# A change to a kernel

A Trainium2 kernel in raw Bass. Each change is traced through the code before it is run; then its result is given, and at the end why.

## The inputs

From the reference program:

~~~python
D_MODEL = 1024
BATCH = 1
SEQ = 1024
DEPTH = 1
CHUNK = 64
RET_HEADS = 8
RET_DQK = 64
RET_DV = 128
SB_HEADS = 8
SB_DH = 64
SB_BLOCK = 128
D_FF = 4 * D_MODEL
ROPE_BASE = 10000.0
EPS = 1e-6
RET_QK = RET_HEADS * RET_DQK
RET_V = RET_HEADS * RET_DV
SB_W = SB_HEADS * SB_DH
IN_SPLITS = (RET_QK, RET_QK, RET_V, RET_V, SB_W, SB_W, SB_W, D_MODEL, D_MODEL)
D_IN = 2 * RET_QK + 2 * RET_V + 3 * SB_W + 2 * D_MODEL
kernel_name = "hybrid_retention_stickbreaking_block"
_drawn_inputs = setup_inputs
def setup_inputs(seed: int = 0) -> dict:
    key = jax.random.key(seed)
    ks = jax.random.split(key, 18)
    nrm = jax.random.normal
    f32 = jnp.float32
    x = nrm(ks[0], (BATCH, SEQ, D_MODEL), f32)
    c = nrm(ks[1], (BATCH, D_MODEL), f32)
    offset = jax.random.randint(ks[2], (BATCH, 1), 0, 256, dtype=jnp.int32) * CHUNK
    positions = (offset + jnp.arange(SEQ, dtype=jnp.int32)[None, :]).astype(jnp.int32)
    ada_w = nrm(ks[3], (DEPTH, D_MODEL, 6 * D_MODEL), f32) * D_MODEL ** -0.5
    ada_b = 0.01 * nrm(ks[4], (DEPTH, 6 * D_MODEL), f32)
    pre_mix_g = 1.0 + 0.02 * nrm(ks[5], (DEPTH, D_MODEL), f32)
    post_mix_g = 1.0 + 0.02 * nrm(ks[6], (DEPTH, D_MODEL), f32)
    pre_ffn_g = 1.0 + 0.02 * nrm(ks[7], (DEPTH, D_MODEL), f32)
    post_ffn_g = 1.0 + 0.02 * nrm(ks[8], (DEPTH, D_MODEL), f32)
    w_in = nrm(ks[9], (DEPTH, D_MODEL, D_IN), f32) * D_MODEL ** -0.5
    ret_gn_g = 1.0 + 0.02 * nrm(ks[10], (DEPTH, RET_V), f32)
    w_ret_branch = nrm(ks[11], (DEPTH, RET_V, D_MODEL), f32) * RET_V ** -0.5
    w_sb_branch = nrm(ks[12], (DEPTH, SB_W, D_MODEL), f32) * SB_W ** -0.5
    w_out = nrm(ks[13], (DEPTH, D_MODEL, D_MODEL), f32) * D_MODEL ** -0.5
    w_ff1 = nrm(ks[14], (DEPTH, D_MODEL, D_FF), f32) * D_MODEL ** -0.5
    w_ff2 = nrm(ks[15], (DEPTH, D_FF, D_MODEL), f32) * D_FF ** -0.5
    return {"x": x, "c": c, "positions": positions, "ada_w": ada_w, "ada_b": ada_b,
            "pre_mix_g": pre_mix_g, "post_mix_g": post_mix_g, "pre_ffn_g": pre_ffn_g,
            "post_ffn_g": post_ffn_g, "w_in": w_in, "ret_gn_g": ret_gn_g,
            "w_ret_branch": w_ret_branch, "w_sb_branch": w_sb_branch, "w_out": w_out,
            "w_ff1": w_ff1, "w_ff2": w_ff2}
def setup_inputs(seed=0):
    import zlib
    import numpy as np
    out = dict(_drawn_inputs(seed))
    spreads = {}
    factors = {'ada_b': 3.199,
     'pre_mix_g': 3.441,
     'post_mix_g': 4.805,
     'pre_ffn_g': 53.121,
     'post_ffn_g': 81.11,
     'ret_gn_g': 60.729}
    for name, (base, spread) in spreads.items():
        noise = np.random.default_rng([zlib.crc32(name.encode()), seed]).standard_normal(out[name].shape)
        drawn = base * np.exp(spread * noise) if base else spread * noise
        out[name] = __import__('jax').numpy.asarray(drawn.astype(out[name].dtype))
    for name, factor in factors.items():
        out[name] = (out[name] * factor).astype(out[name].dtype)
    return out
~~~

## The kernel

This version passes the check below. Parts that the changes do not touch are left out, as marked.

~~~python
import math
from contextlib import ExitStack
import numpy as np
import concourse.bass as bass
from concourse import mybir
P = 128
D = 1024
S = 1024
T = S // P
KC = D // P
HALF = 512
CHUNK = 64
RET_HEADS, RET_DK, RET_DV = 8, 64, 128
SB_DH = 64
EPS = 1e-6
IN_SPLITS = (512, 512, 1024, 1024, 512, 512, 512, D, D)
PIECE = 2048
RAW = PIECE // 2
STICK_G, STICK_TILES = 2, 16
GATE_G, GATE_TILES = 2, 16
RET_G, RET_TILES = 4, 20
MERGE_G, MERGE_TILES = 4, 8
OUT_G, OUT_TILES = 8, 4
FF_G, FF_TILES = 8, 36
FF_UNITS, FF_PRODS, FF_EVS = 11, 7, 32
PC_STICK = 0
PC_GATE = PC_STICK + 3 * STICK_G
PC_RET = PC_GATE + 3 * GATE_G
PC_MERGE = PC_RET + 3 * RET_G
PC_OUT = PC_MERGE + 2 * MERGE_G
PC_FF = PC_OUT + OUT_G
PIECES = PC_FF + 4 * FF_G
TL_STICK = 1
TL_GATE = TL_STICK + STICK_G * STICK_TILES
TL_RET = TL_GATE + GATE_G * GATE_TILES
TL_MERGE = TL_RET + RET_G * RET_TILES
TL_OUT = TL_MERGE + MERGE_G * MERGE_TILES
TL_FF = TL_OUT + OUT_G * OUT_TILES
EA_STICK = 0
EA_GATE = EA_STICK + 16 * STICK_G
EA_RET = EA_GATE + 8 * GATE_G
EA_MERGE = EA_RET + 8 * RET_G
EA_OUT = EA_MERGE + 4 * MERGE_G
EA_FF = EA_OUT + OUT_TILES * OUT_G
EV_GATE = 0
EV_RET = EV_GATE + 8 * GATE_G
EV_MERGE = EV_RET + 12 * RET_G
ADA_V = 8
RAW_STICK = 0
RAW_STICK_IT = 6
RAW_GATE = RAW_STICK + STICK_G * RAW_STICK_IT
RAW_RET = RAW_GATE + 6 * GATE_G
RAW_MERGE = RAW_RET + 6 * RET_G
RAW_OUT = RAW_MERGE + 4 * MERGE_G
RAW_FF = RAW_OUT + 2 * OUT_G
C_C, C_PREMIX, C_PREFFN, C_ADAB, C_GN = 0, 8, 16, 24, 72
C_KDEC, C_ROW2, C_ROW, C_CHUNK, C_FREQ, C_END = 80, 88, 96, 104, 108, 140
MIX = [(c, slice(0, S)) for c in range(6)] + [(c, slice(th * HALF, (th + 1) * HALF)) for th in range(2) for c in (6, 7)]
UNITS = tuple(u for i in range(T) for u in ([(i, 0, i + 1, True)] if i < 4 else [(i, i - 3, i + 1, True), (i, 0, i - 3, False)]))
N_UNITS = len(UNITS)
ALL_UNITS = 4 * N_UNITS
FIRST_UNIT = tuple(k for k, u in enumerate(UNITS) if u[3])
LAST_UNIT = tuple(k for k, u in enumerate(UNITS) if u[1] == 0)
STICK_TILE = ([("q", 0, 0), ("k", 0, 0)] +
# ... lines 65 to 68 left out
TILE_AT = {t: n for n, t in enumerate(STICK_TILE)}
SLOT_FREE = {TILE_AT["k", 0, 1]: 2, TILE_AT["v", 0, 7]: 3, TILE_AT["k", 1, 1]: 4, TILE_AT["k", 2, 1]: 5, TILE_AT["v", 1, 7]: 6, TILE_AT["k", 3, 1]: 7}
LOW_AFTER = tuple(sum(t[0] in "qk" for t in STICK_TILE[:n]) for n in range(len(STICK_TILE) + 1))
STICK_BESIDE = {
# ... lines 73 to 80 left out
CHUNKS_AFTER = {1: (8, 9, 10), 2: (11, 12, 13), 3: (14, 15)}
ADA_PE = (2, 10)
ADA_RING = 3
ADA_ORDER = (1, 0, 2, 4, 3, 5)
TT = ((0, 0), (1, 0), (0, 1), (1, 1))
P1, P4, P6, P5, P7, P3, P2 = range(7)
P_FSLOT = (0, 1, 2, 0, 1, 2, 0)
P_WSLOT = (0, 1, 2, 3, 0, 1, 2)
H_ORDER = ((0, 0), (0, 1), (1, 0), (1, 1), (2, 0), (2, 1), (3, 1), (3, 0))
H_TOKENS = tuple((c, th) for th in range(2) for c in range(4))
C_FREE = (28 - FF_TILES, 32 - FF_TILES, 0, 24 - FF_TILES)
W_FREE = (2, 4, 6, 8, 12, 16, 20)
W_FREE_TOKENS = (5, 6, 7, 8, 12, 16, 20)
F_FREE = (0, 28 - FF_TILES, 32 - FF_TILES, 12, 16, 20, 24)
E_P1, E_P4, E_P6, E_P5, E_P7, E_P3, E_P2 = 0, 4, 8, 12, 16, 24, 28
class Steps:
    def __init__(self, eng, sem):
        self.eng, self.sem, self.n, self.add = eng, sem, 0, None
    def __call__(self, instruction):
        self.n += 1
        instruction.then_inc(self.sem, 1)
        self.eng.wait_ge(self.sem, self.n if self.add is None else self.add + self.n)
    def enter(self, it, per):
        self.add, self.first, self.per = it * per, self.n, per
    def leave(self, turns):
        assert self.n - self.first == self.per, (self.n - self.first, self.per)
        self.n, self.add = self.first + turns * self.per, None
def build_block(nc, x, wstream, ada, ada_rows, smalls, pos, ident, maskd, dprime, adab, postg, out, m1_dram, mods, x2_dram):
    f32, f32r, bf16, i32 = mybir.dt.float32, mybir.dt.float32r, mybir.dt.bfloat16, mybir.dt.int32
    ALU, ACT = mybir.AluOpType, mybir.ActivationFunctionType
    ds = bass.ds
    ctx = ExitStack()
    with ctx:
        def sem(name):
            return ctx.enter_context(nc.semaphore(name))
        def sb(name, shape, dt, c=ctx):
            return c.enter_context(nc.sbuf_tensor(name, shape, dt))
# ... lines 118 to 158 left out
        with ExitStack() as c:
# ... lines 160 to 167 left out
            uu = sb("uu", [P, 2, 2, HALF + 8], f32, c)
            id_b = sb("id_b", [P, P], bf16, c)
            msk_b = sb("msk_b", [P, P], bf16, c)
            ada_r = sb("ada_r", [P, ADA_RING, RAW], f32, c)
        with ExitStack() as c:
# ... lines 173 to 206 left out
        def halves(ap):
            return ap.rearrange("p (a n) -> p a n", a=2)
        gT = qkT[:, :, :].rearrange("p (h a) n -> p h (a n)", h=2)
        ps = ctx.enter_context(nc.psum_tensor("ps", [P, 8, HALF], f32))
# ... lines 211 to 215 left out
        def chunk_bank(u):
            return ps[:, 2 + u % 6 if u < 8 else 4 + (u - 8) % 3, :]
        def x_slot(i):
            return xs[:, (i + 4) % T, :]
        def ada_bank(v, hv):
            return px[0:1, (0, 2, 0, 0)[v] + hv, :]
        def qk_bank(t):
            return ps[:, (6, 7, 0, 1, 2, 3, 6, 7)[t], 0:256]
        def tile_bank(n):
            return ps[:, n, :] if n < 2 else ps[:, 3, :] if n % 2 == 0 else ps[:, 7, :]
        def z_bank(x, w):
            return ps[:, x % 3, 0:w]
        smalls_in, masks_in, n1_recip, x_rows_in, c_ready = sem("smalls_in"), sem("masks_in"), sem("n1_recip"), [sem(f"x_rows_in{n}") for n in range(6)], sem("c_ready")
# ... lines 229 to 231 left out
        gemm_done = sem("gemm_done")
        ev_act, ev_dve = sem("ev_act"), sem("ev_dve")
# ... lines 234 to 239 left out
        ada_in = [sem(f"ada_in{n}") for n in range(ADA_V + 1)]
        qk_low, ada_half = sem("qk_low"), sem("ada_half")
        z_done, sg_done, scan_done, a_done = sem("z_done"), sem("sg_done"), sem("scan_done"), sem("a_done")
        at_tr, at_ready, av_done = sem("at_tr"), sem("at_ready"), sem("av_done")
        sbt_ready, sbt_split, pad_set = sem("sbt_ready"), sem("sbt_split"), sem("pad_set")
# ... lines 245 to 262 left out
        def _(sp):
            def load(src, slot, after):
                if after is not None:
                    sp.wait_ge(*after)
                sp.dma_start(raw[:, slot, :], src).then_inc(raw_full[slot], 16)
            xv = x.rearrange("(t p) d -> p t d", p=P)
            def x_load(n, lo, hi):
                sp.dma_start(xs[:, (lo + 4) % T:(hi + 3) % T + 1, :], xv[:, lo:hi, :]).then_inc(x_rows_in[n], 16)
            def ada_load(n, lo, hi):
                sp.dma_start(ada_s[:, lo:hi, :], ada[lo:hi, :, :].rearrange("k p n -> p k n")).then_inc(ada_in[n], 16)
# ... lines 273 to 282 left out
            def piece_in(n):
                for h in range(2):
                    load(wstream[2 * n + h, :, :], h, (w_split, 4 * n + 2 * h - 2))
            def ada_rows_in(lo, hi):
                for m in range(lo, hi):
                    if m >= ADA_RING:
                        sp.wait_ge(ada_acc, m - ADA_RING + 1)
                    sp.dma_start(ada_r[:, m % ADA_RING, :], ada_rows[m, :, :]).then_inc(ada_row_in[m % ADA_RING], 16)
# ... lines 291 to 308 left out
            def unit(g, j):
                return wstream[ds(2 * PC_FF + 8 * g + j, 1), :, :].rearrange("a p n -> (a p) n")
            def ff_second(g, b, after):
                sp.wait_ge(*after)
                sp.dma_start(w2[:, b, :], unit(g, 4 + b)).then_inc(w2_in[b], 16)
# ... lines 314 to 335 left out
        def _(pool):
            def piece(n, use, slot, free):
                if free is not None:
                    pool.wait_ge(gemm_done, free)
                for h in range(2):
                    part = slice(h * RAW, (h + 1) * RAW)
                    pool.wait_ge(raw_full[h], 16 * use)
                    nc.gpsimd.tensor_tensor(w_hi[:, slot, part], raw[:, h, :], zero[:, 0:1].broadcast_to([P, RAW]), ALU.add).then_inc(w_split, 1)
                    pool.wait_ge(w_split, 4 * n + 2 * h + 1)
                    nc.gpsimd.tensor_tensor(w_lo[:, slot, part], raw[:, h, :], w_hi[:, slot, part].bitcast(f32),
                                            ALU.subtract).then_inc(w_split, 1)
# ... lines 347 to 372 left out
            def add(out_, in0, in1, op):
                return nc.gpsimd.tensor_tensor(out_, in0, in1, op)
            def low(g, u, slot, src):
                pool.wait_ge(ff_whi, FF_UNITS * g + u + 1)
                add(w_lo4[:, slot, :], src, w_hi4[:, slot, :].bitcast(f32), ALU.subtract).then_inc(ff_wlo, 1)
            def ff_group(g):
# ... lines 379 to 387 left out
                add(t2, b22, b11, ALU.subtract).then_inc(ff_t, 1)
                if not first:
                    pool.wait_ge(ff_lo, FF_PRODS * g)
                pool.wait_ge(w2_in[2], 16 * g + 16)
# ... lines 392 to 415 left out
            low(FF_G - 1, 7, 3, b22)
        @block.tensor
        def _(pe):
            def tile(outp, lhs, rhs, chunks, sem=gemm_done, ready=None):
                for k in range(chunks):
                    if ready:
                        pe.wait_ge(*ready(k))
                    (lh, ll), (rh, rl) = lhs(k), rhs(k)
                    nc.tensor.matmul(outp, lh, rh, start=(k == 0), stop=False)
                    nc.tensor.matmul(outp, lh, rl, start=False, stop=False)
                    last = nc.tensor.matmul(outp, ll, rh, start=False, stop=(k == chunks - 1))
                last.then_inc(sem, 1)
            def piece_T(n, slot, xh, xl, free, banks=pg, chunks=KC, cols=256, order=TT, after=None):
                pe.wait_ge(w_split, 4 * n + 4)
                for j, (m, th) in enumerate(order):
                    if free(j) is not None:
                        pe.wait_ge(*free(j))
                    tile(banks[:, j % 4, :],
                         lambda k: tuple(w[:, slot, k * cols + m * P:k * cols + (m + 1) * P] for w in (w_hi, w_lo)),
                         lambda k: (xh[:, k, th * HALF:(th + 1) * HALF], xl[:, k, th * HALF:(th + 1) * HALF]),
                         chunks)
                    if after:
                        after(j)
            def piece_N(n, slot, xh, xl, free, chunks=KC, cols=256, after=None, tiles=range(T), bank=lambda t: pg[:, t % 4, 0:256], ready=None):
                pe.wait_ge(w_split, 4 * n + 4)
                for t in tiles:
                    if free(t) is not None:
                        pe.wait_ge(*free(t))
                    tile(bank(t),
                         lambda k: (xh[:, k, t * P:(t + 1) * P], xl[:, k, t * P:(t + 1) * P]),
                         lambda k: tuple(w[:, slot, k * cols:(k + 1) * cols] for w in (w_hi, w_lo)),
                         chunks, ready=ready if t == tiles[0] else None)
                    if after:
                        after(t)
            pe.sem_inc(gemm_done, 1)
            pe.wait_ge(masks_in, 32)
            pe.wait_ge(dve_own, 1)
            def x_transposed(u):
                th, c = divmod(u, KC)
                if u in (0, 8):
                    pe.wait_ge(n1_x, 4 * (th + 1))
                if u in (6, 7):
                    pe.wait_ge(n1_split, 2 * (u - 5))
                if u >= 11:
                    pe.wait_ge(n1_split, 2 * (u - 2))
                for q in range(4):
                    last = nc.tensor.transpose(chunk_bank(u)[:, q * P:(q + 1) * P],
                                               x_slot(4 * th + q)[:, c * P:(c + 1) * P], id_f[:, :])
                last.then_inc(n1_tr, 1)
            def ada_columns(v, rows_, vector, start, stop):
                for c in range(KC):
                    last = nc.tensor.matmul(ps[:, 0, v * KC + c:v * KC + c + 1], rows_[:, c * P:(c + 1) * P], vector,
                                            start=(start and c == 0), stop=stop, skip_group_check=True)
                return last
            def ada_slice(n):
                v, k = divmod(n, ADA_V)
                if n == 2:
                    pe.wait_ge(c_ready, 2)
                pe.wait_ge(ada_in[n // 2 if n < 15 else 8], 16)
                return ada_columns(v, ada_s[:, n, :], silu_c[:, k:k + 1], n == 2, False)
            def ada_summed(v):
                pe.wait_ge(ada_sum, 7 if v == 0 else 14)
                return ada_columns(v, sg[:, v, :, :].rearrange("p h n -> p (h n)"), ones[:, 0:1], False, True)
            ada_slice(2)
            for u in range(6):
                x_transposed(u)
            ada_summed(0)
            ada_slice(10)
            ada_summed(1).then_inc(ada_mm, 1)
            def passes(outp, hi, lo, r_hi_, r_lo_, start, stop):
                nc.tensor.matmul(outp, hi, r_hi_, start=start, stop=False)
                nc.tensor.matmul(outp, hi, r_lo_, start=False, stop=False)
                return nc.tensor.matmul(outp, lo, r_hi_, start=False, stop=stop)
            def scores(U):
                G, k = divmod(U, N_UNITS)
                i, b0, b1, diagonal = UNITS[k]
                w = (b1 - b0) * P
                if k in (0, 4):
                    pe.wait_ge(qk_low, LOW_AFTER[TILE_AT["k", G, k // 4] + 1])
                if U:
                    pe.wait_ge(sg_done, 4 * U - 2)
                hi, lo = qk_hi[G % 2], qk_lo[G % 2]
                for n, (a, b) in enumerate(((hi, hi), (lo, hi), (hi, lo))):
                    for h in range(2):
                        rows_ = slice(64 * h, 64 * h + 64)
                        last = nc.tensor.matmul(z_bank(2 * U + h, w), a[rows_, 0, i * P:(i + 1) * P], b[rows_, 1, b0 * P:b1 * P],
                                                start=(n == 0), stop=(n == 2 and not diagonal))
                        if n == 2 and not diagonal:
                            last.then_inc(z_done, 1)
                if diagonal:
                    for h in range(2):
                        nc.tensor.matmul(z_bank(2 * U + h, w)[:, w - P:w], id_b[:, :], msk_b[:, :], start=False, stop=True).then_inc(z_done, 1)
            def weights_transposed(U):
                _, b0, b1, _ = UNITS[U % N_UNITS]
                pe.wait_ge(a_done, U + 1)
                if U:
                    pe.wait_ge(at_ready, U)
                for n in range(2 * (b1 - b0)):
                    h, b = divmod(n, b1 - b0)
                    for r in range(2):
                        part = slice(64 * r, 64 * r + 64)
                        last = nc.tensor.transpose(px[:, r, 64 * n:64 * n + 64], sg[part, U % 2, h, b * P:(b + 1) * P], id_f[part, part])
                        if n == 2 * (b1 - b0) - 1:
                            last.then_inc(at_tr, 1)
            def times_v(U):
                G, k = divmod(U, N_UNITS)
                i, b0, b1, _ = UNITS[k]
                g, sub = divmod(G, 2)
                I = T * G + i
                pe.wait_ge(at_ready, U + 1)
                if sub == 0 and k in FIRST_UNIT:
                    pe.wait_ge(ev_act, EA_STICK + TILE_AT["v", g, i] + 1)
                if k in FIRST_UNIT and I:
                    pe.wait_ge(sbt_ready, I)
                for b in range(b0, b1):
                    for h in range(2):
                        half = slice(h * SB_DH, (h + 1) * SB_DH)
                        last = nc.tensor.matmul(px[half, 2, 0:P].rearrange("p (r q) -> p r q", r=2), vs[:, g, b, sub, half],
                                                aT[:, :, 64 * (h * (b1 - b0) + b - b0):64 * (h * (b1 - b0) + b - b0) + 64],
                                                start=(k in FIRST_UNIT and b == b0), stop=(k in LAST_UNIT and b == b1 - 1))
                if k in LAST_UNIT:
                    last.then_inc(av_done, 1)
            def stick_tile(n, k0=0, k1=KC):
                kind, at, tok = STICK_TILE[n]
                piece = 3 * (at // 2) + 2 * (at % 2) if kind in "qk" else 3 * at + 1 if kind == "v" else PC_GATE
                slot = piece % 2
                if k0 == 0:
                    pe.wait_ge(w_split, 4 * piece + 4)
                    if n >= 4:
                        pe.wait_ge(*((ev_act, EA_STICK + n - 1) if STICK_TILE[n - 2][0] in "va" else (qk_low, LOW_AFTER[n - 1])))
                for k in range(k0, k1):
                    if kind == "v":
                        l, r_ = ((a[:, k, tok * P:(tok + 1) * P] for a in (a_hi, a_lo)), (w[:, slot, k * 256:(k + 1) * 256] for w in (w_hi, w_lo)))
                    else:
                        m, th = ("qk".index(kind), tok) if kind in "qk" else TT[tok]
                        l, r_ = ((w[:, slot, k * 256 + m * P:k * 256 + (m + 1) * P] for w in (w_hi, w_lo)),
                                 (a[:, k, th * HALF:(th + 1) * HALF] for a in (a_hi, a_lo)))
                    last = passes(tile_bank(n)[:, 0:256 if kind == "v" else HALF], *l, *r_, k == 0, k == KC - 1)
                if k1 == KC:
                    last.then_inc(gemm_done, 1)
            def gate_tile(j):
                m, th = TT[j]
                pe.wait_ge(w_split, 4 * (PC_GATE + 1) + 4)
                if j < 3:
                    pe.wait_ge(sg_done, 4 * ALL_UNITS - 4 + 2 * j)
                else:
                    pe.wait_ge(ev_act, EA_GATE + 3)
                tile(pg[:, j, :], lambda k: tuple(w[:, 1, k * 256 + m * P:k * 256 + (m + 1) * P] for w in (w_hi, w_lo)),
                     lambda k: tuple(a[:, k, th * HALF:(th + 1) * HALF] for a in (a_hi, a_lo)), KC)
            for k in range(KC):
                pe.wait_ge(n1_split, 2 * (k + 1))
                stick_tile(0, k, k + 1)
                stick_tile(1, k, k + 1)
                if k < 2:
                    x_transposed(6 + k)
            for u in CHUNKS_AFTER[1]:
                x_transposed(u)
            for U in range(ALL_UNITS + 2):
                if U == 2:
                    pe.wait_ge(n1_split, 32)
                if U >= 2:
                    weights_transposed(U - 2)
                if U < ALL_UNITS:
                    scores(U)
                for n, k0, k1 in STICK_BESIDE.get(U, ()):
                    stick_tile(n, k0, k1)
                    for u in CHUNKS_AFTER.get(n, ()):
                        x_transposed(u)
                if U >= ALL_UNITS:
                    gate_tile(U - ALL_UNITS)
                if U >= 2:
                    times_v(U - 2)
            def ada_row(v):
                pe.wait_ge(ada_acc, 8 * v + 8)
                if v == 3:
                    pe.wait_ge(ada_ev, 2 + 2 * v)
                for hv in range(2):
                    last = nc.tensor.matmul(ada_bank(v, hv), ones[:, 0:1], acc[:, v, hv, :], start=True, stop=True)
                last.then_inc(ada_mm, 1)
            for g in range(GATE_G):
                ea, ev = EA_GATE + 8 * g, EV_GATE + 8 * g
                n = PC_GATE + 3 * g
                if g:
                    piece_T(n, g % 2, a_hi, a_lo, lambda j: (ev_dve, ev - 3 + j))
                    ada_row(1)
                    piece_T(n + 1, 1 - g % 2, a_hi, a_lo, lambda j: (ev_act, ea + j + 1))
                    ada_row(2)
                else:
                    gate_tile(2)
                    gate_tile(3)
                    pe.wait_ge(sbt_split, 8)
                piece_T(n + 2, g % 2, sbt_hi, sbt_lo, lambda j: (ev_act, ea + j + 5) if j < 4 else (ev_dve, ev + j - 3),
                        chunks=4, cols=HALF, order=tuple((m, th) for m in range(4) for th in range(2)))
                ada_row(3 * g)
            def ret_group(g, sub, it):
                ea, ev = EA_RET + 8 * g, EV_RET + 12 * g
                n = PC_RET + 3 * g
                def qk_transposed(i):
                    pe.wait_ge(rot_done, 8 * g + i + 1)
                    if i >= 2:
                        pe.wait_ge(qkT_ready, 8 * g + i - 1)
                    for m in range(2):
                        last = nc.tensor.transpose(px[:, i % 2, m * P:(m + 1) * P], qk[:, i, m * P:(m + 1) * P], id_f[:, :])
                    last.then_inc(qk_tr, 1)
                def before(t):
                    if g and t < 3:
                        for u in ((0, 1), (2,), (3,))[t]:
                            r_transposed(g - 1, u)
                piece_N(n, sub, a_hi, a_lo, lambda t: None if t < 2 else (ev_dve, ev - 5 + t) if t < 6 else (ev_dve, ev + t - 5),
                        after=before, bank=qk_bank)
                piece_N(n + 1, 1 - sub, a_hi, a_lo,
                        lambda t: (ev_dve, ev + 3 + t) if t < 4 else (ev_act, ea + t - 3), after=qk_transposed)
                def scores(i):
                    pe.wait_ge(qkT_ready, 8 * g + (8 if i == 0 else i + 1))
                    for h in range(2):
                        last = nc.tensor.matmul(s_banks[:, h, :], qkT[64 * h:64 * h + 64, i, P:2 * P],
                                                qkT[64 * h:64 * h + 64, i, 0:P], start=True, stop=True)
                    last.then_inc(s_done, 1)
                def g_steps(lo, hi):
                    for step in range(lo, hi):
                        (m, th), k = TT[step // KC], step % KC
                        out_ = pg[:, step // KC, :]
                        (wh, wl), (xh, xl) = ((a[:, sub, k * 256 + m * P:k * 256 + (m + 1) * P] for a in (w_hi, w_lo)),
                                              (a[:, k, th * HALF:(th + 1) * HALF] for a in (a_hi, a_lo)))
                        nc.tensor.matmul(out_, wh, xh, start=(k == 0), stop=False)
                        nc.tensor.matmul(out_, wh, xl, start=False, stop=False)
                        last = nc.tensor.matmul(out_, wl, xh, start=False, stop=(k == KC - 1))
                        if k == KC - 1:
                            last.then_inc(gemm_done, 1)
# ... lines 645 to 647 left out
                for i in range(T):
                    if i < T - 1:
                        pe.wait_ge(kdec_done, 8 * g + i + 1)
                        if i:
                            pe.wait_ge(state_done, 7 * g + i)
                        nc.tensor.matmul(kv_bank, qk[:, i, P:2 * P], vr[:, i, :], start=True, stop=True).then_inc(kv_done, 1)
                    g_steps(3 * i, 3 * i + 1)
                    pe.wait_ge(st_ready, 8 * g + i + 1)
# ... lines 656 to 658 left out
                    for h in range(2):
                        e = slice(h * RET_DV, (h + 1) * RET_DV)
                        last = nc.tensor.matmul(o_banks[:, h, :], st_sb[:, i % 2, h, :], vr[:, i, e], start=True, stop=(i == 0))
                    if i:
                        for h in range(2):
                            e = slice(h * RET_DV, (h + 1) * RET_DV)
                            last = nc.tensor.matmul(o_banks[:, h, :], qkT[64 * h:64 * h + 64, i, 0:P],
                                                    state[64 * h:64 * h + 64, (i - 1) % 2, e], start=False, stop=True)
                    last.then_inc(o_done, 1)
                    if i < T - 1:
# ... lines 669 to 672 left out
            def r_transposed(g, u):
                th, h = divmod(u, 2)
                pe.wait_ge(rnorm_done, 16 * g + 8 * (th + 1))
                if u >= 2:
                    pe.wait_ge(r_gated, 4 * g + u - 1)
                for q in range(4):
                    last = nc.tensor.transpose(px[:, u % 2, q * P:(q + 1) * P],
                                               qk[:, 4 * th + q, h * P:(h + 1) * P], id_f[:, :])
                last.then_inc(r_tr, 1)
            for g in range(RET_G):
                ret_group(g, g % 2, g // 2)
            def last_r(j):
                for u in ((0, 1), (2,), (3,), ())[j]:
                    r_transposed(RET_G - 1, u)
# ... lines 687 to 692 left out
            def h2_transposed(u):
                th, c = divmod(u, KC)
                pe.wait_ge(n2_x, 4 * (th + 1))
                if u >= 4:
                    pe.wait_ge(n2_split, 2 * (u - 3))
                for q in range(4):
                    src = xb[:, q, c * P:(c + 1) * P] if th else x_lo[:, 2 * q + c // 4, (c % 4) * P:(c % 4 + 1) * P]
                    last = nc.tensor.transpose(px[:, u % 4, q * P:(q + 1) * P], src, id_f[:, :])
                last.then_inc(n2_tr, 1)
            for p in range(OUT_G):
                if p == 4:
                    pe.wait_ge(mix_lo, 10)
                def after(t):
                    idx = 4 * p + t % 4 - 24
                    if 0 <= idx < 4:
                        h2_transposed(2 * idx)
                        h2_transposed(2 * idx + 1)
# ... lines 710 to 713 left out
            def weight_half(slot, c):
                return tuple(w[:, slot, c * HALF:(c + 1) * HALF] for w in (w_hi4, w_lo4))
            def hidden_half(slot, c, t):
                return tuple(f[:, slot, c, t * P:(t + 1) * P] for f in (f_hi, f_lo))
            def ff_hidden(g, order):
                for j, (c, th) in enumerate(order):
                    pe.wait_ge(ff_wlo, FF_UNITS * g + c + 1)
                    if j >= 4 or isinstance(g, int) and g == 0:
                        pe.wait_ge(ev_act, EA_FF + 8 * g + j - 3)
                    else:
                        pe.wait_ge(ff_ev, FF_EVS * g - FF_EVS + E_P3 + j + 1)
                    tile(pg[:, j % 4, :],
                         lambda k: tuple(w[:, c, k * P:(k + 1) * P] for w in (w_hi4, w_lo4)),
                         lambda k: tuple(r_[:, k, th * HALF:(th + 1) * HALF] for r_ in (r_hi, r_lo)), KC,
                         ready=(lambda k: (n2_split, 4 * j + 2 * k + 2)) if isinstance(g, int) and g == 0 and j % 4 == 0 else None)
                    if isinstance(g, int) and g == 0 and j in (2, 3):
                        for u in range(4 * j, 4 * j + 4):
                            h2_transposed(u)
            def product(g, i, banks, start, free):
                pe.wait_ge(ff_wlo, FF_UNITS * g + 4 + i + 1)
                pe.wait_ge(ff_lo, FF_PRODS * g + i + 1)
                for t in range(4):
                    if free(t) is not None:
                        pe.wait_ge(*free(t))
                    for c in range(2):
                        (fh, fl), (wh, wl) = hidden_half(P_FSLOT[i], c, t), weight_half(P_WSLOT[i], c)
                        nc.tensor.matmul(banks[:, t, :], fh, wh, start=(start and c == 0), stop=False, skip_group_check=not start)
                        nc.tensor.matmul(banks[:, t, :], fh, wl, start=False, stop=False, skip_group_check=not start)
                        last = nc.tensor.matmul(banks[:, t, :], fl, wh, start=False, stop=(c == 1), skip_group_check=not start)
                    last.then_inc(gemm_done, 1)
            def ff_group(g):
                ea, ev = EA_FF + 8 * g, FF_EVS * g
                first = isinstance(g, int)
                ff_hidden(g, H_TOKENS if first else H_ORDER)
                product(g, P1, px, True, lambda t: None if first else (ff_ev, ev - FF_EVS + E_P2 + t + 1))
                product(g, P4, pg, True, lambda t: (ev_act, ea + 4 + t + 1))
                product(g, P6, px, False, lambda t: (ff_ev, ev + E_P1 + t + 1))
                product(g, P5, pg, True, lambda t: (ff_ev, ev + E_P4 + t + 1))
                product(g, P7, px, False, lambda t: (ff_ev, ev + E_P6 + t + 1))
                product(g, P3, pg, False, lambda t: (ff_ev, ev + E_P5 + t + 1))
                product(g, P2, px, True, lambda t: (ff_ev, ev + E_P7 + 2 * t + 2))
            def ff_last(g):
                ev = FF_EVS * g
                ff_hidden(g, H_TOKENS)
                for n in range(16):
# ... lines 759 to 766 left out
                    for k in range(4):
                        b, c = divmod(k, 2)
                        if t in (0, 4) and c == 0:
                            pe.wait_ge(ff_lo, FF_PRODS * g + t // 4 * 2 + b + 1)
                        if n < 2 and c == 0:
                            pe.wait_ge(ff_wlo, FF_UNITS * g + 4 + 2 * d + b + 1)
                        if t < 4:
# ... lines 774 to 778 left out
                        wh, wl = weight_half(2 * d + b, c)
                        nc.tensor.matmul(bank, fh, wh, start=(k == 0), stop=False)
                        nc.tensor.matmul(bank, fh, wl, start=False, stop=False)
                        last = nc.tensor.matmul(bank, fl, wh, start=False, stop=(k == 3))
                    last.then_inc(gemm_done, 1)
            ff_group(0)
# ... lines 785 to 788 left out
        def _(act):
# ... lines 790 to 795 left out
            def piece_high(n, h):
                act.wait_ge(raw_full[h], 16 * (n + 1))
                nc.scalar.activation(w_hi[:, n % 2, h * RAW:(h + 1) * RAW], raw[:, h, :], ACT.Copy).then_inc(stick_whi, 1)
            piece_high(0, 0)
            piece_high(0, 1)
            def square_x(i):
                if i in (0, 2) or i >= 4:
                    act.wait_ge(x_rows_in[i // 2 if i < 4 else i - 2], 16)
                own(nc.scalar.activation(sq[:, :], x_slot(i), ACT.Square, scale=D ** -0.5, accum_out=tiny[:, i:i + 1]))
            def root_x(th):
                nc.scalar.activation(tiny[:, 16 + 4 * th:20 + 4 * th], tiny[:, 4 * th:4 * th + 4], ACT.Sqrt,
                                     bias=tiny[:, 91:92]).then_inc(n1_root, 1)
            def scale_x(u):
                c = u % KC
                act.wait_ge(n1_tr, u + 1)
                nc.scalar.activation(chunk_bank(u), chunk_bank(u), ACT.Identity, bias=shift1[:, c:c + 1],
                                     scale=scale1[:, c:c + 1]).then_inc(n1_sc, 1)
# ... lines 813 to 829 left out
            def high(n):
                kind, at, tok = STICK_TILE[n]
                bank = tile_bank(n)
                act.wait_ge(gemm_done, TL_STICK + n + 1)
                if kind == "v":
                    nc.scalar.activation(vs[:, at, tok, :, :].rearrange("p a d -> p (a d)"), bank[:, 0:256], ACT.Copy).then_inc(ev_act, 1)
                elif kind == "a":
                    m, th = TT[tok]
                    nc.scalar.activation(m1s[:, m, th * HALF:(th + 1) * HALF], bank, ACT.Sigmoid).then_inc(ev_act, 1)
                else:
                    nc.scalar.activation(qk_hi[at % 2][:, "qk".index(kind), tok * HALF:(tok + 1) * HALF], bank, ACT.Copy,
                                         scale=SB_DH ** -0.5 if kind == "q" else 1.0).then_inc(ev_act, 1)
# ... lines 842 to 844 left out
            for u in CHUNKS_AFTER[1]:
                scale_x(u)
            for U in range(ALL_UNITS + 3):
                if U >= 3 and (U - 3) % N_UNITS in LAST_UNIT:
                    G, k = divmod(U - 3, N_UNITS)
                    i = UNITS[k][0]
                    act.wait_ge(av_done, T * G + i + 1)
                    nc.scalar.activation(sbt_f[:, G, i * P:(i + 1) * P], px[:, 2, 0:P], ACT.Copy).then_inc(sbt_ready, 1)
                if 2 <= U < ALL_UNITS + 2:
                    _, b0, b1, _ = UNITS[(U - 2) % N_UNITS]
                    w = (b1 - b0) * P
                    act.wait_ge(at_tr, 2 * (U - 1))
                    nc.scalar.activation(aT[:, :, 0:w], px[:, 0:2, 0:w], ACT.Copy).then_inc(at_ready, 1)
                if U < ALL_UNITS:
                    _, b0, b1, _ = UNITS[U % N_UNITS]
                    w = (b1 - b0) * P
                    for h in range(2):
                        z = z_bank(2 * U + h, w)
                        act.wait_ge(z_done, 2 * U + h + 1)
                        nc.scalar.activation(uu[:, U % 2, h, HALF - w:HALF], z, ACT.Sigmoid, scale=-1.0).then_inc(sg_done, 1)
                        nc.scalar.activation(sg[:, U % 2, h, 0:w], z, ACT.Sigmoid).then_inc(sg_done, 1)
                if late is not None:
                    piece_high(late, 1)
                    late = None
# ... lines 869 to 876 left out
            def row_out(v):
                act.wait_ge(ada_mm, 1 + v + 1)
                for hv in range(2):
                    nc.scalar.activation(acc[0:1, v, hv, :], ada_bank(v, hv), ACT.Copy).then_inc(ada_ev, 1)
                act.wait_ge(ada_ev, 2 + 2 * v + 2)
                act.dma_start(mods[v:v + 1, :], acc[0:1, v, :, :].rearrange("p a n -> p (a n)")).then_inc(mods_out, 16)
            for g in range(GATE_G):
                for j in range(8):
                    if g == 0 and j < 4:
                        continue
                    m, th = TT[j % 4]
                    act.wait_ge(gemm_done, TL_GATE + GATE_TILES * g + j + 1)
                    nc.scalar.activation(m1s[:, 4 * g + 2 * (j // 4) + m, th * HALF:(th + 1) * HALF],
                                         pg[:, j % 4, :], ACT.Sigmoid).then_inc(ev_act, 1)
                    if g and j in (3, 7):
                        row_out(1 + j // 4)
                row_out(3 * g)
# ... lines 894 to 945 left out
            def root_mean_square(src, mean, root, sem, squares=scratch):
                own(nc.scalar.activation(squares, src, ACT.Square, scale=D ** -0.5, accum_out=mean))
                nc.scalar.activation(root, mean, ACT.Sqrt, bias=tiny[:, 91:92]).then_inc(sem, 1)
            def square_y(t):
                act.wait_ge(ev_act, EA_OUT + (16 if t < 4 else 29 + t - 4))
                root_mean_square(y[:, t, :], tiny[:, t:t + 1], tiny[:, 16 + t:17 + t], y_root)
            def square_x2(t):
                act.wait_ge(x2_ready, t + 1)
                act.dma_start(x2_dram[:, t, :], y[:, t, :]).then_inc(x2_out, 16)
                root_mean_square(y[:, t, :], tiny[:, 8 + t:9 + t], tiny[:, 24 + t:25 + t], x2_root)
            def scale_h2(u):
                c = u % KC
                act.wait_ge(n2_tr, u + 1)
                nc.scalar.activation(px[:, u % 4, :], px[:, u % 4, :], ACT.Identity, bias=shift2[:, c:c + 1],
                                     scale=scale2[:, c:c + 1]).then_inc(n2_sc, 1)
            def out_high(j, h):
                act.wait_ge(raw_full[h], 16 * (RAW_OUT // 2 + j + 1))
                act.wait_ge(gemm_done, TL_OUT + OUT_TILES * (j - 1))
                nc.scalar.activation(w_hi[:, j % 2, h * RAW:(h + 1) * RAW], raw[:, h, :], ACT.Copy).then_inc(out_whi, 1)
            def ff_high(c):
                act.wait_ge(raw_full[c % 2], 16 * (RAW_FF // 2 + c // 2 + 1))
                act.wait_ge(gemm_done, TL_FF - 4 if c < 2 else TL_FF)
                nc.scalar.activation(w_hi4[:, c, :], raw[:, c % 2, :], ACT.Copy).then_inc(ff_whi, 1)
            act.wait_ge(cols_ready, 1)
            for e in range(OUT_TILES * OUT_G):
# ... lines 971 to 982 left out
                if 2 <= idx < 6:
                    square_x2(idx - 2)
                if 15 <= e < 25 and e % 4 in (3, 0):
                    out_high((e + 1) // 4 + 1, 0 if e % 4 == 3 else 1)
                if e in (27, 28):
# ... lines 988 to 1005 left out
            def w_high(slot, src, free, *ready):
                act.wait_ge(*ready)
                act.wait_ge(gemm_done, free)
                nc.scalar.activation(w_hi4[:, slot, :], src, ACT.Copy).then_inc(ff_whi, 1)
            def w_first(g, c):
                w_high(c, raw[:, c % 2, :], TL_FF + FF_TILES * g + C_FREE[c], raw_full[c % 2], 16 * (RAW_FF // 2 + c // 2 + 1) + 32 * g)
            def hidden(g, order, j):
                c, th = order[j]
                part = hid[:, c, th * HALF:(th + 1) * HALF]
                act.wait_ge(gemm_done, TL_FF + FF_TILES * g + j + 1)
                nc.scalar.activation(part, pg[:, j % 4, :], ACT.Relu).then_inc(ev_act, 1)
                act.wait_ge(ev_act, EA_FF + 8 * g + j + 1)
                nc.scalar.activation(part, part, ACT.Square).then_inc(ff_sq, 1)
            def ff_group(g):
                tl, first = TL_FF + FF_TILES * g, isinstance(g, int)
                order = H_TOKENS if first else H_ORDER
                def w_second(i, src, *ready):
                    w_high(P_WSLOT[i], src, tl + (W_FREE_TOKENS if first else W_FREE)[i], *ready)
                def f_high(i, src, *ready):
                    act.wait_ge(*ready)
                    act.wait_ge(gemm_done, tl + F_FREE[i])
                    nc.scalar.activation(f_hi[:, P_FSLOT[i], :, :], src, ACT.Copy).then_inc(ff_hi, 1)
                if not first:
                    w_first(g, 2)
                    w_first(g, 3)
# ... lines 1031 to 1066 left out
                def f_high(dst, src, free, sq):
                    act.wait_ge(ff_sq, 8 * g + sq)
                    act.wait_ge(gemm_done, free)
                    nc.scalar.activation(dst, src, ACT.Copy).then_inc(ff_hi, 1)
# ... lines 1071 to 1100 left out
        def _(dve):
            own = Steps(dve, dve_own)
            V = nc.vector
# ... lines 1104 to 1131 left out
            def recip_x(th):
                dve.wait_ge(n1_root, th + 1)
                V.reciprocal(tiny[:, 24 + 4 * th:28 + 4 * th], tiny[:, 16 + 4 * th:20 + 4 * th]).then_inc(n1_recip, 1)
# ... lines 1135 to 1154 left out
            def split_x(u):
                th, c = divmod(u, KC)
                cols = slice(th * HALF, (th + 1) * HALF)
                dve.wait_ge(n1_sc, u + 1)
                V.tensor_copy(a_hi[:, c, cols], chunk_bank(u)).then_inc(n1_split, 1)
                dve.wait_ge(n1_split, 2 * u + 1)
                V.tensor_tensor(a_lo[:, c, cols], chunk_bank(u), a_hi[:, c, cols].bitcast(f32), ALU.subtract).then_inc(n1_split, 1)
# ... lines 1162 to 1167 left out
            def low(n):
                kind, at, tok = STICK_TILE[n]
                m, cols = "qk".index(kind), slice(tok * HALF, (tok + 1) * HALF)
                dve.wait_ge(ev_act, EA_STICK + n + 1)
                V.scalar_tensor_tensor(qk_lo[at % 2][:, m, cols], tile_bank(n), 1.0 if m else SB_DH ** -0.5,
                                       qk_hi[at % 2][:, m, cols].bitcast(f32), ALU.mult, ALU.subtract).then_inc(qk_low, 1)
            low(0)
            low(1)
# ... lines 1176 to 1178 left out
            for U in range(ALL_UNITS):
# ... lines 1180 to 1188 left out
                for h in range(2):
                    run = uu[:, slot, h, HALF - w:HALF if diagonal else HALF + 1][:, ::-1]
                    dve.wait_ge(sg_done, 4 * U + 2 * h + 1)
                    V.tensor_tensor_scan(run, run, run, 1.0, ALU.mult, ALU.bypass).then_inc(scan_done, 1)
                dve.wait_ge(scan_done, 2 * U + 2)
                if k not in LAST_UNIT:
                    V.tensor_copy(uu[:, 1, :, HALF:HALF + 1], uu[:, 0, :, 0:1]).then_inc(pad_set, 1)
                    pads += 1
                dve.wait_ge(sg_done, 4 * U + 4)
                V.tensor_tensor(sg[:, slot, :, 0:w], sg[:, slot, :, 0:w], uu[:, slot, :, HALF - w + 1:HALF + 1], ALU.mult).then_inc(a_done, 1)
                for n, _, k1 in STICK_BESIDE.get(U, ()):
# ... lines 1200 to 1208 left out
            def ada_step(m):
# ... lines 1210 to 1212 left out
                for e in range(2):
# ... lines 1214 to 1223 left out
                    last.then_inc((ada_half, ada_acc)[e], 1)
            dve.wait_ge(at_tr, 2 * ALL_UNITS)
            for g in range(GATE_G):
                for m in range(12, 28) if g else range(4):
# ... lines 1228 to 1239 left out
                def psum4(i):
                    return qk_bank(i).rearrange("p (a h d) -> p a h d", a=4, h=2)
# ... lines 1242 to 1262 left out
                def stats(i):
                    dve.wait_ge(o_copied, 8 * g + i + 1)
                    for h in range(2):
                        last = V.bn_stats(st6[:, h, i, :], qk[:, i, h * P:(h + 1) * P])
                    return last
# ... lines 1268 to 1312 left out
                def low(u):
                    th, h = divmod(u, 2)
                    cols = slice(th * HALF, (th + 1) * HALF)
                    dve.wait_ge(r_hi_done, 4 * g + u + 1)
                    hi, lo = (t[:, ds(2 * g + h, 1), cols].rearrange("p a n -> p (a n)") for t in (r_hi, r_lo))
                    V.tensor_tensor(lo, wide[:, u % 2, :], hi.bitcast(f32), ALU.subtract).then_inc(r_lo_done, 1)
# ... lines 1319 to 1336 left out
            def merge(g, after=None):
                for j in range(4):
                    m, th = TT[j]
                    cols = slice(th * HALF, (th + 1) * HALF)
                    dst = m1[:, 2 * g + m, cols] if isinstance(g, int) else m1[:, ds(2 * g + m, 1), cols].rearrange("p a n -> p (a n)")
                    dve.wait_ge(gemm_done, TL_MERGE + MERGE_TILES * g + 4 + j + 1)
                    dve.wait_ge(ev_act, EA_MERGE + 4 * g + j + 1)
                    V.tensor_tensor(gate[:, j % 2, :], px[:, j, :], gate[:, j % 2, :], ALU.mult).then_inc(ev_dve, 1)
                    dve.wait_ge(ev_dve, EV_MERGE + 4 * g + j + 1)
                    V.tensor_tensor(dst, dst, gate[:, j % 2, :], ALU.add).then_inc(gl_mm, 1)
                    if after:
                        after(j)
            def split_mixed(lo, hi):
                for u in range(lo, hi):
                    c, cols = MIX[u]
                    dve.wait_ge(mix_hi, u + 1)
                    V.tensor_tensor(a_lo[:, c, cols], m1[:, c, cols], a_hi[:, c, cols].bitcast(f32), ALU.subtract).then_inc(mix_lo, 1)
# ... lines 1354 to 1365 left out
            def x_tile(t):
                return x_lo[:, 2 * t:2 * t + 2, :] if t < 4 else x_hi[:, 2 * t - 8:2 * t - 6, :] if t < 7 else halves(xb[:, 3, :])
            def add_y(t):
                dve.wait_ge(y_root, t + 1)
                own(V.reciprocal(tiny[:, 32 + t:33 + t], tiny[:, 16 + t:17 + t]))
                own(V.scalar_tensor_tensor(halves(y[:, t, :]), halves(y[:, t, :]), tiny[:, 32 + t:33 + t], gtg1, ALU.mult, ALU.mult))
                if t in (0, 4, 7):
                    dve.wait_ge(*{0: (x_in[0], 64), 4: (x_in[1], 48), 7: (x_in[2], 16)}[t])
                V.tensor_tensor(halves(y[:, t, :]), halves(y[:, t, :]), x_tile(t), ALU.add).then_inc(x2_ready, 1)
            def norm_x2(t):
                dve.wait_ge(x2_root, t + 1)
                dve.wait_ge(x2_ready, t + 1)
                own(V.reciprocal(tiny[:, 40 + t:41 + t], tiny[:, 24 + t:25 + t]))
                if t == 4:
                    dve.wait_ge(gemm_done, TL_FF)
                V.tensor_scalar(halves(xb[:, t - 4, :]) if t >= 4 else x_tile(t), halves(y[:, t, :]),
                                tiny[:, 40 + t:41 + t], None, ALU.mult).then_inc(n2_x, 1)
            def split_h2(u):
                th, c = divmod(u, KC)
                cols = slice(th * HALF, (th + 1) * HALF)
                dve.wait_ge(n2_sc, u + 1)
                V.tensor_copy(r_hi[:, c, cols], px[:, u % 4, :]).then_inc(n2_split, 1)
                dve.wait_ge(n2_split, 2 * u + 1)
                V.tensor_tensor(r_lo[:, c, cols], px[:, u % 4, :], r_hi[:, c, cols].bitcast(f32), ALU.subtract).then_inc(n2_split, 1)
# ... lines 1390 to 1394 left out
            def second_gate_row():
                dve.wait_ge(rows2_in, 48)
                own(V.tensor_tensor(gtg2[:, :], gtg2[:, :], adab2, ALU.add))
                V.tensor_tensor(gtg2[:, :], gtg2[:, :], postg2, ALU.mult).then_inc(gtg2_ready, 1)
                dve.wait_ge(gtg2_ready, 1)
            def finish(t):
                dve.wait_ge(fin_root, t + 1)
                own(V.reciprocal(tiny[:, 32 + t:33 + t], tiny[:, 16 + t:17 + t]))
                own(V.scalar_tensor_tensor(y[:, t, :], y[:, t, :], tiny[:, 32 + t:33 + t], gtg2[:, :], ALU.mult, ALU.mult))
                if t == 0:
                    dve.wait_ge(fin_x2, 32)
                V.tensor_tensor(y[:, t, :], y[:, t, :], rl_f[:, t, :], ALU.add).then_inc(fin_ready, 1)
# ... lines 1407 to 1409 left out
                def f_low(i, src):
                    dve.wait_ge(ff_hi, FF_PRODS * g + i + 1)
                    V.tensor_tensor(f_lo[:, P_FSLOT[i], :, :], src, f_hi[:, P_FSLOT[i], :, :].bitcast(f32), ALU.subtract).then_inc(ff_lo, 1)
                def evict(i, t, bank, th, d, op, before):
                    dst = y[:, 4 * th + t, d * HALF:(d + 1) * HALF]
                    dve.wait_ge(gemm_done, tl + 8 + 4 * i + t + 1)
                    if first and before == ev:
                        if op == ALU.subtract:
                            V.tensor_scalar(dst, bank, -1.0, None, ALU.mult).then_inc(ff_ev, 1)
                        else:
                            V.tensor_copy(dst, bank).then_inc(ff_ev, 1)
                        return
                    dve.wait_ge(ff_ev, before)
                    V.tensor_tensor(dst, dst, bank, op).then_inc(ff_ev, 1)
# ... lines 1424 to 1479 left out
    def tall(w, *cols):
        block = np.concatenate([w[:, a:a + n] for a, n in cols], axis=1)
        return block.reshape(KC, P, 256).transpose(1, 0, 2).reshape(P, PIECE)
    def flat(w, row, col):
        return w[row:row + HALF, col:col + HALF].reshape(4, P, HALF).transpose(1, 0, 2).reshape(P, PIECE)
    ps = []
# ... lines 1486 to 1518 left out
def kernel(x, c, positions, ada_w, ada_b, pre_mix_g, post_mix_g, pre_ffn_g, post_ffn_g,
# ... lines 1520 to 1522 left out
    A = lambda a: np.asarray(a)
# ... lines 1524 to 1547 left out
    args = [nc.dram_tensor(k, v.shape, mybir.dt.from_np(v.dtype), kind="ExternalInput").ap() for k, v in ins.items()]
    args.append(nc.dram_tensor("out", (S, D), mybir.dt.float32, kind="ExternalOutput").ap())
    for name, shape in (("m1_dram", (P, KC, S)), ("mods", (4, D)), ("x2_dram", (P, T, D))):
        args.append(nc.dram_tensor(name, shape, mybir.dt.float32).ap())
# ... lines 1552 to 1555 left out
~~~

## The check

Each version is built for the chip and then run in the instruction-level simulator with its race detector on. The run must end, and the outputs must be finite and agree with the reference within bounds. A version can fail by a data race, a semaphore race, a deadlock, NaN or inf, wrong values, a read of memory that it has not written, or a refusal by the build. The simulator fills memory that was never written with NaN and refuses most reads of bytes that still belong to an earlier tile. The race detector takes semaphore waits and drains, with what follows from them, as order. Queue order serves between TensorE's matmuls and transposes, except in the row-tile case below; on another engine it does not order a compute instruction's write after an earlier compute instruction's read, whatever the distance. It also counts as data races, when nothing orders them, two engines on one PSUM bank and 32-partition quadrant, reads included; two matmuls from different row tiles of one tiling mode into one bank and quadrant; and two Pool instructions in which different Q7 cores both read or both write the same 16 partitions, the cores being counted from each operand's start partition. A wait on an engine's compute instruction covers its earlier compute instructions. Most reads of SBUF or PSUM bytes last written under another tensor's name are refused, padding included.

## Change 1, to the kernel above

~~~diff
--- before.py
+++ after.py
@@ -492,19 +492,24 @@
                 w = (b1 - b0) * P
                 if k in (0, 4):
                     pe.wait_ge(qk_low, LOW_AFTER[TILE_AT["k", G, k // 4] + 1])
-                if U:
+                if U and not diagonal:
                     pe.wait_ge(sg_done, 4 * U - 2)
                 hi, lo = qk_hi[G % 2], qk_lo[G % 2]
                 for n, (a, b) in enumerate(((hi, hi), (lo, hi), (hi, lo))):
                     for h in range(2):
                         rows_ = slice(64 * h, 64 * h + 64)
                         last = nc.tensor.matmul(z_bank(2 * U + h, w), a[rows_, 0, i * P:(i + 1) * P], b[rows_, 1, b0 * P:b1 * P],
-                                                start=(n == 0), stop=(n == 2 and not diagonal))
-                        if n == 2 and not diagonal:
+                                                start=(n == 0 and not diagonal), stop=(n == 2), skip_group_check=diagonal)
+                        if n == 2:
                             last.then_inc(z_done, 1)
+            def mask_first(U):
+                _, b0, b1, diagonal = UNITS[U % N_UNITS]
+                w = (b1 - b0) * P
                 if diagonal:
+                    if U:
+                        pe.wait_ge(sg_done, 4 * U - 2)
                     for h in range(2):
-                        nc.tensor.matmul(z_bank(2 * U + h, w)[:, w - P:w], id_b[:, :], msk_b[:, :], start=False, stop=True).then_inc(z_done, 1)
+                        nc.tensor.matmul(z_bank(2 * U + h, w)[:, w - P:w], id_b[:, :], msk_b[:, :], start=True, stop=False, skip_group_check=True)
             def weights_transposed(U):
                 _, b0, b1, _ = UNITS[U % N_UNITS]
                 pe.wait_ge(a_done, U + 1)
@@ -570,6 +575,7 @@
                     x_transposed(6 + k)
             for u in CHUNKS_AFTER[1]:
                 x_transposed(u)
+            mask_first(0)
             for U in range(ALL_UNITS + 2):
                 if U == 2:
                     pe.wait_ge(n1_split, 32)
@@ -583,6 +589,8 @@
                         x_transposed(u)
                 if U >= ALL_UNITS:
                     gate_tile(U - ALL_UNITS)
+                if U + 1 < ALL_UNITS:
+                    mask_first(U + 1)
                 if U >= 2:
                     times_v(U - 2)
             def ada_row(v):
~~~

### Trace

1. The diff, hunk by hunk.
 - Hunk 1a: in `scores`, the wait `(sg_done, 4 * U - 2)` now applies only when the unit is not diagonal.
 - Hunk 1b: the score matmuls of a diagonal unit lose their `start`. The `n == 2` pass now stops the group and increments `z_done` for every unit.
 - Hunk 1c: a new `mask_first(U)` puts the mask matmul first, with `start=True`, into the last 128 columns of the two z banks. It waits on `sg_done` only if `U` is nonzero.
 - Hunk 2: `mask_first(0)` is called before the U loop.
 - Hunk 3: `mask_first(U + 1)` is called in trip U, before `times_v(U - 2)`.

2. Unit table. `UNITS` has 4 single units plus 4 pairs, so `N_UNITS` = 12 and `ALL_UNITS` = 48. Diagonal units are k = 0, 1, 2, 3, 4, 6, 8, 10. For U = 0 the tuple is (0, 0, 1, True), so w = 128 and the mask goes to columns 0:128.

3. Does accumulating onto the mask give the same sum? The Trainium skill's PSUM page says a `first_mm` matmul clears the bits over the whole bank in the written quadrants, then sets them on its own columns; a later matmul without it adds where the bit is set and overwrites where it is clear. Take U = 3, w = 512. The mask sets columns 384:512 of all four quadrants. The first hi·hi pass then overwrites columns 0:384 and adds on 384:512, and the later two passes add everywhere. The sum is mask plus scores in every column, so the arithmetic holds. Both calls carry `skip_group_check`, which covers the partial overlap of the group.

4. `z_done` count. Previously each unit gave two increments: from pass n = 2 when not diagonal, from the mask when diagonal. Now pass n = 2 gives two in each case and the mask gives none. ACT waits for `2 * U + h + 1`, and the increments come in h order, so 1 and 2 for U = 0 and 95 and 96 for U = 47 still match.

5. Bank reuse inside the loop. `z_bank(x, w)` is `ps[:, x % 3, 0:w]`. `mask_first(U + 1)` writes x = 2U+2 and 2U+3. For U + 1 = 2 these are x = 4 and 5, banks 1 and 2. Bank 1 was last used by x = 1 (U = 0, h = 1), whose two sigmoids end at `sg_done` = 4. Bank 2 was last used by x = 2 (U = 1, h = 0), ending at `sg_done` = 6. The wait is 4·2 − 2 = 6, which covers both. For U + 1 = 46 it is 182, the same formula. For U + 1 = 1 the banks are 2 and 0: the wait is 2, which covers x = 0's reads of bank 0.

6. Bank 2 at U + 1 = 1 was earlier `chunk_bank(0)` and, with 2 + 6 % 6 = 2, `chunk_bank(6)`. Those reads by ACT and DVE end with `n1_split` ≥ 14. The k = 7 trip of the first stick loop waits for `n1_split` ≥ 16 on the TensorE queue, before any of this. Closed.

7. Could the earlier wait block TensorE for ever? In trip U it needs `sg_done` ≥ 4U + 2, that is, ACT's sigmoids of unit U with h = 0. ACT in trip U first needs `av_done` for unit U − 3, given by `times_v(U - 3)` in TensorE trip U − 1. It then needs `at_tr` ≥ 2(U − 1), given by `weights_transposed(U - 2)` at the head of trip U, and `z_done`, given by `scores(U)`. All of these precede the new wait in queue order, and none needs `times_v(U - 2)`. At U = 2 the wait is 10 while TensorE has issued scores 0 to 2. No cycle appears in the printed lines.

8. Row tiles. The mask matmul has K = 128 and the score passes have K = 64 at rows 0 or 64, each h in its own bank. The only overlap in one bank is between a full-height matmul and a 64-row one, which are not two row tiles of one tiling mode. The two 64-row tiles never meet in one bank without the `sg_done` wait between them. Queue order serves.

9. What else lands between mask and scores? `stick_tile` for n ≥ 2 (banks 3 and 7) and the later `x_transposed` calls (banks 4, 5 and 6) do not: they stand ahead of the mask call. `weights_transposed` and `times_v` write `px[:, 0:3]`; the definition of `px` is left out, but those writes already ran beside live z banks. `gate_tile` in `pg` runs only for U ≥ 48, when no mask call is made. This side shows no fault.

10. Now the call `mask_first(0)`. With U = 0 its guard `if U:` skips the only wait. It writes `z_bank(0, 128)` = bank 0 and `z_bank(1, 128)` = bank 1, columns 0:128, all 128 partitions. What is in those banks? `tile_bank(n)` is `ps[:, n, :] if n < 2`, so bank 0 holds stick tile 0 (q, tok 0) and bank 1 holds stick tile 1 (k, tok 0), finished at k = 7 just before.

11. Who reads those tiles? ACT's `high(n)` waits for `gemm_done` ≥ `TL_STICK + n + 1`, that is 2 and 3, and copies the bank to `qk_hi`. DVE's `low(n)` waits for `ev_act` ≥ n + 1 and reads `tile_bank(n)` again, then increments `qk_low`. All four reads start only after the stick tiles complete.

12. What held TensorE off before? `scores(0)` starts with `pe.wait_ge(qk_low, LOW_AFTER[TILE_AT["k", G, k // 4] + 1])`. With `TILE_AT["k",0,0]` = 1 this is `LOW_AFTER[2]` = 2, so both `low` calls, and through them both `high` calls, were over. The old mask matmul came behind that wait. The new one comes before it.

13. Does any wait between the last `stick_tile(1, 7, 8)` and `mask_first(0)` imply those reads? Only `x_transposed` of 8, 9, 10 stands there. u = 8 waits for `n1_x` ≥ 8, the normalized x rows; u = 9 and 10 wait for nothing. The lines that increment `n1_x` are left out, but that count concerns `x_slot` tiles, and no printed line places it after `low(1)`. The `n1_split` ≥ 16 wait comes before tile 1 is finished, so it cannot cover reads of it.

14. Consequence. TensorE writes banks 0 and 1 while `high(0)`, `high(1)`, `low(0)` and `low(1)` have no order before it. Both sides touch all quadrants of the same banks and the same columns 0:128. The skill's PSUM page names TensorE-write against an ACT or DVE read on one bank and quadrant as a collision. A mask that landed before the copies would also replace the first 128 q and k columns, so wrong values could follow, but the unordered access is met first.

15. Mask operands: `id_b` and `msk_b` are written in left-out lines; TensorE's printed early waits are `masks_in` ≥ 32 and `dve_own` ≥ 1. No claim is made on them.

16. Weighing. The in-loop masks, counts, accumulation and progress all hold. The prologue call overwrites two banks with no wait behind their reads, on every schedule the printed lines allow. The forecast is a data race in PSUM banks 0 and 1 at `mask_first(0)`, ahead of any value comparison.

Verdict before the run: it fails with a data race (chance of passing: 4 in 100).

### Result

The version failed with a data race.

~~~text
PsumBankConflict: PSUM bank conflict (core 0): PE WRITE(ps) and the earlier Activation READ(ps) both use PSUM bank 0, partitions 0-31, and nothing orders them: the earlier instruction is Activation instruction #32 and engine PE is only synchronized with Activation instructions through #31.
Prior Instruction I-9233 : ACT Activation wait:S[gemm_done]>=2 out=[dt.float32r@qk_hi0_set:[[2048, 128], [1, 512]]] in=[dt.float32@ps_set:[[4096, 128], [1, 512]], 0, 0.125, 0] func=ActivationFunctionType.Copy  update:S[ev_act]++1
Current Instruction I-935 :  PE Matmult out=[dt.float32@ps_set:[[4096, 128], [1, 128]]] in=[dt.bfloat16@msk_b_set:[[128, 128], [1, 128]], dt.bfloat16@id_b_set:[[128, 128], [1, 128]]] start_tensor_calc=True stop_tensor_calc=False tile_size=(128, 128) tile_position=(0, 0) 
~~~

## Trying a fix

Steps 10 to 14 found this: the 128-column Matmult of `msk_b` into bank 0 is `mask_first(0)`, and Activation #32, waiting for `gemm_done` >= 2 and writing `qk_hi0`, is `high(0)`. The prologue mask needs the `qk_low` >= 2 wait that still stands only in `scores(0)`.

~~~diff
--- before.py
+++ after.py
@@ -509,4 +509,6 @@
                     if U:
                         pe.wait_ge(sg_done, 4 * U - 2)
+                    else:
+                        pe.wait_ge(qk_low, LOW_AFTER[TILE_AT["k", 0, 0] + 1])
                     for h in range(2):
                         nc.tensor.matmul(z_bank(2 * U + h, w)[:, w - P:w], id_b[:, :], msk_b[:, :], start=True, stop=False, skip_group_check=True)
~~~

Two `qk_low` increments follow both DVE reads, and `low(n)` waits for `high(n)`, so one wait covers banks 0 and 1. `scores(0)` makes the same wait directly afterwards, so no new deadlock can arise there. In-loop masks keep their `sg_done` wait. The remaining risk is a hidden fault in left-out lines, or the simulator's treatment of a group that starts on 128 columns and widens. Chance of passing: 88 in 100.

The patched version passed the check.

The run confirms that `qk_low` >= 2 orders `mask_first(0)` behind the reads of banks 0 and 1; the patched version was not run on a chip. The patch cures the fault. The mask still comes before the scores, and `mask_first(0)` gives up only a start ahead of those reads, since `scores(0)` makes the same wait next. No other printed `mask_first` call lacks its guard.

## Why change 1 failed

The rule is in the check's text and in the Trainium skill's PSUM page: a TensorE write beside a ScalarE or VectorE read on one bank and quadrant raises `PSUM_COLLISION` and can return wrong data. Before the change the wait on `qk_low` at the head of `scores(0)` protected the mask too. A chip would be exposed, and a mask that lands before the copy would replace q or k values (not run).

The trace in hindsight. The forecast was right. Steps 10 to 13 decided it, and they hold: the skipped guard, the shared banks, the readers, and the lost `qk_low` wait of 2.

The patched version passes with the in-loop masks unchanged, which bears out, in the simulator, what steps 3, 7 and 8 say about accumulation onto the mask, progress and row tiles. Step 13 left the `n1_x` increments open because those lines are not printed; the message confirms that nothing there orders the ACT read. Steps 9 and 15 also rested on left-out lines.

To carry over. When a PSUM write is hoisted out of a function, list every wait it stood behind, including those for other buffers, and check the first call separately for who last read that bank under another helper's name.
